# A change to a kernel

A Trainium2 kernel in raw Bass. Each change is traced through the code before it is run; then its result is given, and at the end why.

## The inputs

From the reference program:

~~~python
D_MODEL = 1024
BATCH = 1
SEQ = 256
DEPTH = 1
D_MIX = D_MODEL
ATTN_HEADS = 8
HEAD_DIM = 64
D_ATTN = ATTN_HEADS * HEAD_DIM
CONV_GROUPS = 8
D_CONV = D_MIX - D_ATTN
CONV_WIDTH = 3
IDX_HEADS = 8
IDX_DIM = 64
MAX_TOPK = 256
Q_BLOCK = 128
PEER_HEADS = 8
PEER_KEYS = 128
PEER_EXPERTS = PEER_KEYS * PEER_KEYS
PEER_HALF = 128
PEER_QDIM = 2 * PEER_HALF
PEER_TOPK = 16
EPS = 1e-6
SPLITS = [D_ATTN, D_ATTN, D_ATTN, D_CONV, D_CONV, D_CONV, IDX_HEADS * IDX_DIM, IDX_DIM, IDX_HEADS]
D_IN = sum(SPLITS)
DEPTH_2 = 2
N_Q_HEADS = 8
N_KV_HEADS = 2
ATTN_WIDTH = N_Q_HEADS * HEAD_DIM
KV_WIDTH = N_KV_HEADS * HEAD_DIM
WINDOW = 128
ATTN_BLOCK = 128
GMLP_GROUPS = 4
GMLP_GROUP_DIM = 128
GMLP_WIDTH = GMLP_GROUPS * GMLP_GROUP_DIM
CHUNK = 128
SPLITS_2 = (ATTN_WIDTH, KV_WIDTH, KV_WIDTH, ATTN_WIDTH,
          GMLP_WIDTH, GMLP_WIDTH, GMLP_WIDTH, D_MODEL, D_MODEL)
IN_WIDTH = sum(SPLITS_2)
ALPHA = (2 * DEPTH_2) ** 0.25
BETA = (8 * DEPTH_2) ** -0.25
LN_EPS = 1e-5
def setup_inputs(seed=0):
    out = dict(first_inputs(seed))
    for name, value in second_inputs(seed + 1).items():
        if name != "x":
            out[name + "_2"] = value
    return out
def setup_inputs(seed=0):
    import zlib
    import numpy as np
    out = dict(_drawn_inputs(seed))
    spreads = {}
    factors = {'norm2_w': 3.552,
     'q_norm_w': 8.0,
     'k_norm_w': 8.0,
     'conv_b': 8.0,
     'attn_out_norm_w': 4.049,
     'conv_out_norm_w': 4.512,
     'b_in_2': 8.0,
     'attn_sinks_2': 58.396,
     'gmlp_ln_g_2': 64.0,
     'gmlp_ln_b_2': 64.0,
     'b_spatial_2': 29.177,
     'b_out_2': 3.041}
    for name, (base, spread) in spreads.items():
        noise = np.random.default_rng([zlib.crc32(name.encode()), seed]).standard_normal(out[name].shape)
        drawn = base * np.exp(spread * noise) if base else spread * noise
        out[name] = __import__('jax').numpy.asarray(drawn.astype(out[name].dtype))
    for name, factor in factors.items():
        out[name] = (out[name] * factor).astype(out[name].dtype)
    return out
~~~

## The kernel

This version passes the check below. Parts that the changes do not touch are left out, as marked.

~~~python
from collections import namedtuple
from contextlib import ExitStack
import concourse.bass as bass
from concourse import mybir
ALU = mybir.AluOpType
ACT = mybir.ActivationFunctionType
AX = mybir.AxisListType.X
F32 = mybir.dt.float32
F32R = mybir.dt.float32r
I32 = mybir.dt.int32
U32 = mybir.dt.uint32
P = 128
T = 256
NT = T // P
D = 1024
KC = D // P
HEADS, DH = 8, 64
HC = HEADS * DH // P
# ... lines 19 to 21 left out
EXPERT_HEADS, KEYS, PICKS = 8, 128, 16
# ... lines 23 to 38 left out
N1W, N2W, B_ADA, CONV_W, CONV_B, ATT_W, CNV_W, Q_W, K_W, COLS = 0, 8, 16, 64, 76, 80, 84, 88, 89, 90
# ... lines 40 to 43 left out
UNITS_1 = halves("iq") + [("idx", 0, 136, KC)]
# ... lines 45 to 48 left out
def queries_of(h):
    return ("wq", h * 2 * KEYS, 2 * KEYS, KC)
def keys_of(h):
    return ("sub", h * 2 * KEYS, 4 * KEYS, 1)
# ... lines 53 to 101 left out
class Chain:
    def __init__(self, eng, sem, spare=None):
        self.eng, self.sem, self.base, self.n, self.spare = eng, sem, 0, 0, spare
# ... lines 105 to 107 left out
    def wait(self, back=0):
# ... lines 109 to 111 left out
    def link(self, ins):
        self.mark(ins)
        self.wait()
# ... lines 115 to 120 left out
def build(nc, a, out):
    ctx = ExitStack()
    with ctx:
        def sb(name, shape, dt=F32):
            return ctx.enter_context(nc.sbuf_tensor(name, shape, dt))
        def sem(name):
            return ctx.enter_context(nc.semaphore(name))
# ... lines 128 to 133 left out
        xT = sb("xT", [P, KC, T])
        hT = sb("hT", [P, KC, T])
        work = sb("work", [P, 8192])
        wsT = sb("wsT", [P, LAYERS * 4, P])
        pq = sb("pq", [P, 2, 2, T])
        sink = sb("sink", [P, LAYERS, HEADS])
        cols = sb("cols", [P, COLS])
        lcol = sb("lcol", [P, LAYERS, LCOLS])
        mod = sb("mod", [P, 48])
        gain = sb("gain", [P, KC])
        eps = sb("eps", [P, 2])
        ident = sb("ident", [P, P])
        ones = sb("ones", [P, P])
        mean = sb("mean", [P, P])
        blk = sb("blk", [P, P])
        rstd = sb("rstd", [P, T])
# ... lines 150 to 168 left out
        sq = r1.take(KC * T).rearrange("p (c t) -> p c t", t=T)
# ... lines 170 to 189 left out
        s_all = w2.take(NT * EXPERT_HEADS * 2 * KEYS).rearrange("p (g k) -> p g k", k=2 * KEYS)
# ... lines 191 to 209 left out
        weight = [w3.take(PICKS) for _ in range(2)]
# ... lines 211 to 242 left out
        aux = ctx.enter_context(nc.psum_tensor("aux", [P, 6, 512], F32))
        peer_sum = [aux[:, 2 + 2 * t:4 + 2 * t, :].rearrange("p b n -> p (b n)") for t in range(NT)]
        h2_tok = [pj[:, :, :].rearrange("p b n -> p (b n)"), aux[:, 0:2, :].rearrange("p b n -> p (b n)")]
# ... lines 246 to 253 left out
        squares = sem("squares")
        sums = sem("sums")
        h_weighted, rstd_ready, mod_ready = sem("h_weighted"), sem("rstd_ready"), sem("mod_ready")
        std_ready = sem("std_ready")
        h_ready = sem("h_ready")
        h_scaled = sem("h_scaled")
# ... lines 260 to 262 left out
        h_split, mix_hi, mix_split = sem("h_split"), sem("mix_hi"), sem("mix_split")
        xh_ready, x_split = sem("xh_ready"), sem("x_split")
        y_hi, y_split, merged_hi, merged_split = sem("y_hi"), sem("y_split"), sem("merged_hi"), sem("merged_split")
        taken_act, taken_dve = sem("taken_act"), sem("taken_dve")
        idx_raw, idx_relu, idx_score, idx_causal, keep_ready = (
            sem("idx_raw"), sem("idx_relu"), sem("idx_score"), sem("idx_causal"), sem("keep_ready"))
        qk_sq, qk_sum, qk_std, qk_ready = sem("qk_sq"), sem("qk_sum"), sem("qk_std"), sem("qk_ready")
        u_ready, conv_y, conv_sq, conv_sum, conv_std, conv_done = (
            sem("u_ready"), sem("conv_y"), sem("conv_sq"), sem("conv_sum"), sem("conv_std"), sem("conv_done"))
        def at(l, per, k):
            return k if l is None else l * per + k
        names = ("logits", "negmax", "probs", "p_turned", "p_out", "summed", "y_ready",
                 "y_sq", "y_std", "y_turned", "y_done", "sink_in", "sink_exp")
# ... lines 276 to 281 stand in the diff
        routed, gate_exp, dotted, dots_act, weighted, diag_ready = (
            sem("routed"), sem("gate_exp"), sem("dotted"), sem("dots_act"), sem("weighted"), sem("diag_ready"))
        pair_loaded = [sem(f"pair_loaded{s}") for s in range(SLOTS)]
        pair_used = sem("pair_used")
        x_ready = sem("x_ready")
        bias_iota, bias_lin, bias_ready = sem("bias_iota"), sem("bias_lin"), sem("bias_ready")
        vn_ready, vn_std, vn_stat = sem("vn_ready"), sem("vn_std"), sem("vn_stat")
        mixed, yg_ready, gated = sem("mixed"), sem("yg_ready"), sem("gated")
# ... lines 290 to 299 left out
        def seats(banks):
            out, m = [], 0
            for b, n in enumerate(banks):
# ... lines 303 to 307 left out
        def chunk_out(m, l=None, width=T):
            b, j, _, _ = (SEATS_1 if l is None else SEATS_2)[m]
            return pj[:, b % 2, j * T:j * T + width]
# ... lines 311 to 332 left out
        def bank_free(pe, m, l=None):
            own, at_ = (OWN_1, SEATS_1) if l is None else (OWN_2, SEATS_2)
            b, j, first, _ = at_[m]
# ... lines 336 to 344 left out
        def w_wait(eng, n, l=None):
            if l is None:
                eng.wait_ge(w_loaded[n % RING], 16 * (n // RING + 1))
            else:
                eng.wait_ge(w_loaded[(N1 + n) % RING], l * (16 * N2 // RING) + 16 * ((N1 + n) // RING + 1))
        def w_slot(n, l=None):
            _, _, width, chunks = (UNITS_1 if l is None else UNITS_2)[n]
            s = n % RING if l is None else (N1 + n) % RING
            return wring[:, s, 0:chunks * width].rearrange("p (k n) -> p k n", n=width)
# ... lines 354 to 364 left out
        def split_hi(eng, n, l=None):
            plan, span = (PIECES_1, 0) if l is None else (PIECES_2, SPAN_2)
            if plan[n].column == 0 or (l is not None and HI_2[n - 1] != HI_2[n]):
                w_wait(eng, plan[n].unit, l)
# ... lines 369 to 377 left out
            if l is None or HI_2[n] == "a":
                nc.scalar.copy(parts(n, l)[0], piece_of_unit(n, l)).then_inc(w_hi["a"], 1)
# ... lines 380 to 417 left out
        def _(sp):
            sp.dma_start(xT[:, :, :], a["xT"].rearrange("c p t -> p c t")).then_inc(x_loaded, 16)
# ... lines 420 to 429 left out
            for n, (name, at, width, chunks) in enumerate(UNITS_1):
                if n >= RING:
# ... lines 432 to 436 left out
                    elif UNITS_1[was][0] == "wq":
                        sp.wait_ge(queries, UNITS_1[was][1] // P + 2)
                    else:
                        sp.wait_ge(expert_scores, UNITS_1[was][1] // (2 * KEYS) + 2)
# ... lines 441 to 444 left out
            sp.wait_ge(queries, 2 * EXPERT_HEADS)
            sp.wait_ge(expert_scores, EXPERT_HEADS)
# ... lines 447 to 465 left out
            sp.dma_start(out.rearrange("c p t -> p c t"), xT[:, :, :]).then_inc(stored, 16)
            sp.wait_ge(stored, 16)
        @block.gpsimd
        def _(pool):
            chain = Chain(pool, pool_chain)
            spare = pool_spare
            pool.memset(eps[:, 0:1], RMS_EPS).then_inc(const_ready, 1)
            pool.memset(eps[:, 1:2], LN_EPS).then_inc(const_ready, 1)
            pool.memset(ones[:, :], 1.0).then_inc(const_ready, 1)
            pool.memset(mean[:, :], 1.0 / D).then_inc(const_ready, 1)
# ... lines 476 to 486 left out
            for c in range(KC):
                pool.wait_ge(h_weighted, c + 1)
                pool.tensor_tensor(hT[:, c, :], hT[:, c, :], rstd[:, :], ALU.mult).then_inc(h_scaled, 1)
# ... lines 490 to 502 left out
            for c in range(HC):
                pool.wait_ge(taken_act, base + 4 + c + 1)
                pool.tensor_tensor(u[:, c, 2:], u[:, c, 2:], cc[:, c, :], ALU.mult).then_inc(u_ready, 1)
# ... lines 506 to 522 left out
            with pool.Fori(0, LAYERS) as l:
# ... lines 524 to 527 left out
                pool.wait_ge(taken_dve, l * D2 + D1)
# ... lines 529 to 537 left out
        def _(act):
            chain = Chain(act, act_chain)
            act.dma_start(cbc, a["c"].partition_broadcast(P).rearrange("p o d -> p (o d)")).then_inc(c_loaded, 16)
            act.dma_start(cols[:, :], a["cols"]).then_inc(cols_loaded, 16)
# ... lines 542 to 544 left out
            for c in range(KC):
                nc.scalar.activation(sq[:, c, :], xT[:, c, :], ACT.Square).then_inc(squares, 1)
            act.wait_ge(cols_loaded, 16)
            for c in range(KC):
                nc.scalar.activation(hT[:, c, :], xT[:, c, :], ACT.Copy, scale=cols[:, N1W + c:N1W + c + 1]).then_inc(h_weighted, 1)
            act.wait_ge(const_ready, 2)
            act.wait_ge(sums, 1)
            nc.scalar.activation(rstd[:, :], aux[:, 0, 0:T], ACT.Sqrt, bias=eps[:, 0:1], scale=1.0 / D).then_inc(std_ready, 1)
# ... lines 553 to 558 left out
            for c in range(KC):
                if 2 * c == UNIT_0_AFTER:
                    round_to(2)
                act.wait_ge(h_scaled, c + 1)
# ... lines 563 to 565 left out
                ins.then_inc(h_ready, 1)
# ... lines 567 to 572 left out
            def take(dst, func=ACT.Copy, l=None, width=T, sq_to=None, **kw):
# ... lines 574 to 576 left out
                if sq_to is not None:
                    nc.scalar.activation(sq_to, chunk_out(m, l, width), ACT.Square).then_inc(qk_sq, 1)
                nc.scalar.activation(dst, chunk_out(m, l, width), func, **kw).then_inc(taken_act, 1)
# ... lines 580 to 586 left out
            for b in range(6):
                act.wait_ge(idx_raw, b + 1)
                dst = relu[0][:, b * 512:(b + 1) * 512] if b < 2 else relu[1][:, (b - 2) * 512:(b - 1) * 512]
                nc.scalar.activation(dst, aux[:, b, :], ACT.Relu).then_inc(idx_relu, 1)
# ... lines 591 to 598 left out
            def qk_root(n):
                for b in range(2):
                    act.wait_ge(qk_sum, 2 * n + b + 1)
                    nc.scalar.activation(sq[:, 4 * n + 2 * b:4 * n + 2 * b + 2, :].rearrange("p c t -> p (c t)"),
                                         aux[:, 2 * n + b, :], ACT.Sqrt, bias=eps[:, 0:1], scale=1.0 / DH).then_inc(qk_std, 1)
# ... lines 604 to 617 left out
            def p_out(s, buf, t, l=None):
                for k in range(t + 1):
                    for hh in range(2):
                        b = 2 * t + 2 * k + hh
                        act.wait_ge(s["p_turned"], at(l, 6, b + 1))
                        nc.scalar.copy(probs_T(buf, t, k)[:, 4 * hh:4 * hh + 4, :].rearrange("p h q -> p (h q)"), aux[:, b, :]) \
# ... lines 624 to 629 left out
            nc.scalar.activation(warm[:, :], eps[:, 0:1], ACT.Sqrt)
# ... lines 631 to 637 left out
            for c in range(HC):
                act.wait_ge(conv_y, c + 1)
                nc.scalar.activation(sq[:, c, :], cc[:, c, :], ACT.Square).then_inc(conv_sq, 1)
            for t in range(NT):
                act.wait_ge(att1["y_sq"], t + 1)
                nc.scalar.activation(ystat[:, t, 1:2], ystat[:, t, 0:1], ACT.Sqrt, bias=eps[:, 0:1], scale=1.0 / 512) \
                    .then_inc(att1["y_std"], 1)
            act.wait_ge(conv_sum, 1)
            nc.scalar.activation(rstd[:, :], aux[:, 4, 0:T], ACT.Sqrt, bias=eps[:, 0:1], scale=1.0 / 512).then_inc(conv_std, 1)
            for t in range(NT):
                ts = slice(t * P, (t + 1) * P)
                act.wait_ge(att1["y_turned"], t + 1)
                for c in range(HC):
                    nc.scalar.activation(yaT[:, c, ts], aux[:, 2 + t, c * P:(c + 1) * P], ACT.Copy,
                                         scale=cols[:, ATT_W + c:ATT_W + c + 1]).then_inc(att1["y_done"], 1)
                act.wait_ge(att1["y_done"], (t + 1) * HC)
                nc.scalar.copy(xh[:, 0:HC, ts], yaT[:, :, ts]).then_inc(mix_hi, 1)
# ... lines 655 to 679 stand in the diff
            for h in range(AHEAD + 1):
                score_query(h)
                score_out(h)
                if h:
                    gate_exps(h - 1)
            for g in range(NT * EXPERT_HEADS):
                for k, (first, size) in enumerate(groups_of(g)):
                    some = slice(first, first + size)
                    act.wait_ge(dotted, g * PICKS + first + size)
                    nc.scalar.activation(act_dots[g % 2][:, some], dots[g % 2][:, some], ACT.Gelu_apprx_tanh).then_inc(dots_act, 1)
                    act.wait_ge(weighted, GROUPS_BEFORE[g] + k + 1)
                    for j in range(first, first + size):
                        if g:
                            act.wait_ge(pair_used, (g - 1) * PICKS + j + 1)
                        nc.scalar.activation(diag[:, j, :], ident[:, :], ACT.Copy, scale=weight[g % 2][:, j:j + 1]).then_inc(diag_ready, 1)
                    h = g + AHEAD + 1
                    if h < EXPERT_HEADS and k == 1:
                        score_query(h)
                    if h < EXPERT_HEADS and k == 2:
                        score_out(h)
                if g + AHEAD < NT * EXPERT_HEADS:
# ... lines 701 to 703 left out
            act.wait_ge(routed, NT * EXPERT_HEADS)
            act.dma_start(lnv.rearrange("p l k f -> p (l k f)"),
                          a["lnv"].partition_broadcast(P).rearrange("p o d -> p (o d)")).then_inc(late_loaded, 16)
            def input_hi(l):
                for c in range(KC):
                    act.wait_ge(x_ready, l * KC + (c + 1))
                    nc.scalar.copy(xh[:, c, :], xT[:, c, :]).then_inc(xh_ready, 1)
            input_hi(0)
            with act.Fori(0, LAYERS) as l:
# ... lines 713 to 747 left out
                for t in range(NT):
                    act.wait_ge(vn_stat, l * NT + (t + 1))
                    nc.scalar.activation(mv[:, t, 1:2], mv[:, t, 1:2], ACT.Sqrt, bias=eps[:, 1:2]).then_inc(vn_std, 1)
# ... lines 751 to 760 left out
                for c in range(HC):
                    nc.scalar.copy(xh[:, c, :], ya2T[:, c, :]).then_inc(y_hi, 1)
# ... lines 763 to 766 left out
                for c in range(HC):
                    nc.scalar.copy(xh[:, HC + c, :], ug[:, c, :]).then_inc(y_hi, 1)
                for n in range(46, 52, 2):
                    round_to(n, l)
                for c in range(KC):
                    if c % 2 == 0:
                        round_to(52 + c, l)
                    if c < HC:
                        act.wait_ge(gated, l * KC + (c + 1))
                        nc.scalar.copy(xh[:, c, :], sga[:, c, :]).then_inc(merged_hi, 1)
                for c in range(HC, KC):
                    act.wait_ge(gated, l * KC + (c + 1))
                    nc.scalar.copy(xh[:, c, :], sga[:, c, :]).then_inc(merged_hi, 1)
# ... lines 780 to 782 left out
                for c in range(KC):
                    act.wait_ge(centred, l * KC + (c + 1))
                    nc.scalar.activation(sq2[:, c, :], res[:, c, :], ACT.Square).then_inc(centred_sq, 1)
                act.wait_ge(variances, l + 1)
                nc.scalar.activation(rstd[:, :], aux[:, 1, 0:T], ACT.Sqrt, bias=eps[:, 1:2]).then_inc(ln_std, 1)
                for c in range(KC):
                    act.wait_ge(ln_scaled, l * KC + (c + 1))
                    nc.scalar.activation(xT[:, c, :], res[:, c, :], ACT.Identity, bias=col(LNB + c)).then_inc(x_ready, 1)
                input_hi(l + 1)
        @block.tensor
        def _(pe):
            mm = nc.tensor.matmul
            chunk = [0]
            piece = [0]
            def next_pieces(n, l=None):
                first = piece[0]
# ... lines 799 to 806 left out
            def input_parts(ready, count, at=0):
                seen = set()
                def chunk_parts(k):
                    if k not in seen:
                        pe.wait_ge(ready, count(k))
                        seen.add(k)
                    return xh[:, at + k, :], xl[:, at + k, :]
                return chunk_parts
            def whole(x, n, l=None, between=None, done=1):
                for _ in range(n):
                    hi, lo = parts(next_pieces(1, l), l)
                    chunks = hi.shape[1]
                    m = chunk[0]
                    chunk[0] += 1
                    bank_free(pe, m, l)
                    for k in range(chunks):
                        ins = by_parts(chunk_out(m, l), (hi[:, k, :], lo[:, k, :]), x(k), k == 0, k == chunks - 1)
                        if between:
                            between(k)
                    ins.then_inc(proj, done)
# ... lines 827 to 843 left out
            for c in range(KC):
                pe.wait_ge(squares, c + 1)
                ins = mm(aux[:, 0, 0:T], ones[:, :], sq[:, c, :], start=(c == 0), stop=(c == KC - 1))
            ins.then_inc(sums, 1)
# ... lines 848 to 851 left out
            w_wait(pe, 2)
# ... lines 853 to 886 left out
            def turn_p(s, buf, l=None):
                for t in range(NT):
                    pe.wait_ge(s["probs"], at(l, NT * HEADS, (t + 1) * HEADS))
                    for k in range(t + 1):
                        for h in range(HEADS):
                            b = 2 * t + 2 * k + h // 4
                            ins = nc.tensor.transpose(aux[:, b, (h % 4) * P:(h % 4 + 1) * P], probs(buf, t, h)[:, k * P:(k + 1) * P], ident[:, :])
                            if h % 4 == 3:
                                ins.then_inc(s["p_turned"], 1)
            def sum_v(s, buf, v, l=None):
                for t in range(NT):
                    pe.wait_ge(s["p_out"], at(l, 6, 2 if t == 0 else 6))
                    for h in range(HEADS):
                        for k in range(t + 1):
                            ins = mm(aux[:, t, h * DH:(h + 1) * DH], probs_T(buf, t, k)[:, h, :], v(h, k), start=(k == 0), stop=(k == t))
                    ins.then_inc(s["summed"], 1)
            def turn_y(s, y, l=None):
                for t in range(NT):
                    pe.wait_ge(s["y_ready"], at(l, NT, t + 1))
                    for c in range(HC):
                        ins = nc.tensor.transpose(aux[:, 2 + t, c * P:(c + 1) * P], y[:, t, c * P:(c + 1) * P], ident[:, :])
# ... lines 908 to 910 left out
            pe.wait_ge(qk_std, 4)
            logits(att1, q1, k1)
            whole(h_in, 4)
            whole(h_in, 4)
            turn_p(att1, p_buf)
            sum_v(att1, pt_buf, lambda h, k: v1[:, k, head1(h) * DH:(head1(h) + 1) * DH])
            for c in range(HC):
                pe.wait_ge(conv_sq, c + 1)
                ins = mm(aux[:, 4, 0:T], ones[:, :], sq[:, c, :], start=(c == 0), stop=(c == HC - 1))
# ... lines 920 to 930 stand in the diff
                ins.then_inc(h2_turned, 1)
            def score_query(h):
# ... lines 933 to 943 stand in the diff
                w_wait(pe, n)
                w = w_slot(n)
# ... lines 946 to 952 stand in the diff
                ins.then_inc(expert_scores, 1)
            def sum_pair(t, n):
                pe.wait_ge(diag_ready, n + 1)
                for c in range(KC):
# ... lines 957 to 965 stand in the diff
            for g in range(NT * EXPERT_HEADS):
                if g == EXPERT_HEADS - AHEAD - 1:
                    pe.wait_ge(scores_out, EXPERT_HEADS)
                    turn_h2(1)
                for k, (first, size) in enumerate(groups_of(g)):
                    for j in range(first, first + size):
                        sum_pair(g // EXPERT_HEADS, g * PICKS + j)
                    h = g + AHEAD + 1
                    if h < EXPERT_HEADS and k == 1:
                        score_query(h)
                    if h < EXPERT_HEADS and k == 2:
                        score_keys(h)
            with pe.Fori(0, LAYERS) as l:
# ... lines 979 to 982 left out
                x = input_parts(x_split, lambda k: l * KC + (k + 1))
                whole(x, 4, l)
                whole(x, 1, l)
# ... lines 986 to 990 left out
                for t in range(NT):
                    ts = slice(t * P, (t + 1) * P)
                    for k in range(KC):
                        by_parts(chunk_out(m, l)[:, ts], [z[:, ts] for z in x(k)], (hi[:, k, :], lo[:, k, :]), k == 0, False)
                    ins = mm(chunk_out(m, l)[:, ts], ones[0:1, :], bias_row(RV, P), start=False, stop=True)
# ... lines 996 to 1006 left out
                for t in range(NT):
                    pe.wait_ge(vn_ready, l * NT + (t + 1))
                    for g in range(4):
                        o = aux[:, 4 + t, g * P:(g + 1) * P]
                        mm(o, vg[:, t, g * P:(g + 1) * P], wsT[:, bass.ds(l * 4 + g, 1), :].rearrange("p o t -> p (o t)"), start=True, stop=False)
                        ins = mm(o, ones[0:1, :], bias_row(RSP + g * P, P), start=False, stop=True)
                    ins.then_inc(mixed, 1)
                whole(x, 8, l)
                whole(input_parts(y_split, lambda k: l * 2 * HC + (k + 1)), KC, l)
                whole(input_parts(y_split, lambda k: l * 2 * HC + (HC + k + 1), HC), KC, l)
                merged = input_parts(merged_split, lambda k: l * KC + (k + 1))
                for c in range(0, KC + 2, 2):
                    if c < KC:
                        whole(merged, 2, l)
                    for k in range(max(c - 2, 0), c):
                        pe.wait_ge(taken_dve, l * D2 + (D1 + 2 * KC + k + 1))
                        ins = mm(aux[:, 0, 0:T], mean[:, :], res[:, k, :], start=(k == 0), stop=(k == KC - 1))
                ins.then_inc(means, 1)
                for c in range(KC):
                    pe.wait_ge(centred_sq, l * KC + (c + 1))
                    ins = mm(aux[:, 1, 0:T], mean[:, :], sq2[:, c, :], start=(c == 0), stop=(c == KC - 1))
                ins.then_inc(variances, 1)
        @block.vector
        def _(dve):
# ... lines 1031 to 1033 left out
            def ada_dots(lo, hi):
                for n in range(lo, hi):
                    dve.wait_ge(ada_loaded[n % ADA_RING], 16 * (n // ADA_RING + 1))
                    tile = ada[:, n % ADA_RING, :]
                    v.tensor_tensor_reduce(tile, tile, cbc, 1.0, 0.0, ALU.mult, ALU.add,
                                           mod[:, ada_column(n):ada_column(n) + 1]).then_inc(ada_used, 1)
            def ada_bias(lo, hi):
                dve.wait_ge(ada_used, hi)
                chain.link(v.tensor_tensor(mod[:, lo:hi], mod[:, lo:hi], cols[:, B_ADA + lo:B_ADA + hi], ALU.add))
            def ada_tiles(lo, hi):
                ada_dots(lo, hi)
# ... lines 1045 to 1057 stand in the diff
            def low_to(n, l=None):
                for k in range(lowered[0], n):
                    split_lo(dve, "d", k, l)
                lowered[0] = n
            def h_low(c):
                dve.wait_ge(h_ready, c + 1)
                v.tensor_tensor(xl[:, c, :], hT[:, c, :], full(xh[:, c, :]), ALU.subtract).then_inc(h_split, 1)
            dve.wait_ge(const_ready, 3)
            for c in range(KC):
                ada_dots(2 * c, 2 * c + 2)
                if c == 2:
                    dve.wait_ge(std_ready, 1)
                    v.reciprocal(rstd[:, :], rstd[:, :]).then_inc(rstd_ready, 1)
                dve.wait_ge(ada_used, 2 * c + 2)
                v.tensor_scalar(gain[:, c:c + 1], mod[:, KC + c:KC + c + 1], cols[:, B_ADA + KC + c:B_ADA + KC + c + 1], ones[:, 0:1],
                                ALU.add, ALU.add).then_inc(mod_ready, 1)
                v.tensor_tensor(mod[:, c:c + 1], mod[:, c:c + 1], cols[:, B_ADA + c:B_ADA + c + 1], ALU.add).then_inc(mod_ready, 1)
# ... lines 1075 to 1082 left out
            for h in range(HEADS):
                for t in range(NT):
                    dve.wait_ge(idx_relu, 2 * t + h // (4 >> t) + 1)
                    w, r = iw[:, t, head1(h):head1(h) + 1], probs(relu, t, h)
                    if h == 0:
                        chain.mark(v.tensor_scalar(score[t], r, w, None, ALU.mult))
# ... lines 1089 to 1091 left out
            for t in range(NT):
                chain.wait(back=1 - t)
                v.tensor_scalar(score[t], score[t], IDX_SCALE, None, ALU.mult).then_inc(idx_score, 1)
# ... lines 1095 to 1106 left out
            for t in range(NT):
                chain.wait(back=1 - t)
                v.tensor_scalar(keep[t], keep[t], 1.0, -MASKED, ALU.subtract, ALU.mult).then_inc(keep_ready, 1)
            for n, (z, w) in enumerate(((qn, Q_W), (kn, K_W))):
# ... lines 1111 to 1114 left out
                v.scalar_tensor_tensor(z, z, cols[:, w:w + 1], r, ALU.mult, ALU.mult).then_inc(qk_ready, 1)
# ... lines 1116 to 1127 left out
            for t in range(NT):
                mask_logits(att1, p_buf, lambda t, h: keep[t], t)
                v.tensor_scalar(smax[:, t, :], smax[:, t, :], -1.0, None, ALU.mult).then_inc(att1["negmax"], 1)
# ... lines 1131 to 1148 left out
            for c in range(HC):
                dve.wait_ge(taken_act, base + 8 + c + 1)
                chain.wait(back=HC - 1 - c)
                v.tensor_tensor(cc[:, c, :], cc[:, c, :], cb[:, c, :], ALU.mult).then_inc(conv_y, 1)
            for t in range(NT):
                dve.wait_ge(att1["probs"], (t + 1) * HEADS)
                chain.link(over_sums(att1, ytok, t))
                v.tensor_tensor_reduce(p_buf[t][:, 0:512], ytok[:, t, :], ytok[:, t, :], 1.0, 0.0, ALU.mult, ALU.add,
# ... lines 1157 to 1159 left out
            for t in range(NT):
                dve.wait_ge(att1["y_std"], t + 1)
                chain.link(v.reciprocal(ystat[:, t, 1:2], ystat[:, t, 1:2]))
                v.tensor_scalar(ytok[:, t, :], ytok[:, t, :], ystat[:, t, 1:2], None, ALU.mult).then_inc(att1["y_ready"], 1)
            dve.wait_ge(conv_std, 1)
            chain.link(v.reciprocal(rstd[:, :], rstd[:, :]))
            for c in range(HC):
                v.scalar_tensor_tensor(cc[:, c, :], cc[:, c, :], cols[:, CNV_W + c:CNV_W + c + 1], rstd[:, :], ALU.mult, ALU.mult) \
                    .then_inc(conv_done, 1)
            for t in range(NT):
                ts = slice(t * P, (t + 1) * P)
                dve.wait_ge(mix_hi, t + 1)
                v.tensor_tensor(xl[:, 0:HC, ts], yaT[:, :, ts], full(xh[:, 0:HC, ts]), ALU.subtract).then_inc(mix_split, 1)
            for c in range(HC):
                dve.wait_ge(mix_hi, NT + c + 1)
                v.tensor_tensor(xl[:, HC + c, :], cc[:, c, :], full(xh[:, HC + c, :]), ALU.subtract).then_inc(mix_split, 1)
            late = 4 * KC
            ada_dots(3 * KC + ADA_RING, late)
            for c in range(KC):
                if c in (2, 4):
# ... lines 1180 to 1191 stand in the diff
            def top16(*lists):
                n = len(lists)
                for half in range(2):
                    hs = slice(8 * half, 8 * half + 8)
                    for k, (src, rest, values, index) in enumerate(lists):
                        if half:
                            chain.wait(back=2 * (n - 1) - k)
                        chain.mark(v.max(values[:, hs], rest if half else src))
                    for k, (src, rest, values, index) in enumerate(lists):
                        chain.wait(back=n - 1 + (k if half == 0 else 0))
                        chain.mark(v.max_index(index[:, hs], values[:, hs], rest if half else src))
                        if half == 0:
# ... lines 1204 to 1210 stand in the diff
                                           half_top[:, 0, :].unsqueeze(2).broadcast_to([P, PICKS, PICKS]),
                                           half_top[:, 1, :].unsqueeze(1).broadcast_to([P, PICKS, PICKS]), ALU.add))
                if g:
                    dve.wait_ge(gate_exp, g)
                top16((combo, combo_left, top, pos))
                chain.mark(v.tensor_scalar(negtop, top[:, 0:1], -1.0, None, ALU.mult))
            def route_experts(g):
                chain.mark(v.tensor_scalar(place[:, 0, :], pos, 4, None, ALU.logical_shift_right))
                chain.link(v.tensor_scalar(place[:, 1, :], pos, PICKS - 1, None, ALU.bitwise_and))
                rows_ = hit.rearrange("p s k n -> p (s k) n")
                chain.link(v.tensor_tensor(rows_, count16[:, :].unsqueeze(1).broadcast_to([P, 2 * PICKS, PICKS]),
                                           flat2(place).unsqueeze(2).broadcast_to([P, 2 * PICKS, PICKS]), ALU.is_equal))
                chain.link(v.tensor_tensor(hit, hit, half_idx.unsqueeze(2).broadcast_to([P, 2, PICKS, PICKS]), ALU.mult))
                chain.link(v.tensor_reduce(flat2(picked), rows_, AX, ALU.add))
                if g >= EXPERTS:
                    dve.wait_ge(pair_used, (g - EXPERTS + 1) * PICKS)
                v.scalar_tensor_tensor(expert[g % EXPERTS], picked[:, 0, :], float(KEYS), picked[:, 1, :], ALU.mult, ALU.add).then_inc(routed, 1)
# ... lines 1228 to 1231 left out
            def dot(g, j):
                n = g * PICKS + j
                dve.wait_ge(pair_loaded[n % SLOTS], 16 * (n // SLOTS + 1))
                row = pair(n)[:, 0:D]
                v.tensor_tensor_reduce(row, row, h2_tok[g // EXPERT_HEADS], 1.0, 0.0, ALU.mult, ALU.add,
                                       dots[g % 2][:, j:j + 1]).then_inc(dotted, 1)
            def weigh(g, k, first, size):
                some = slice(first, first + size)
                dve.wait_ge(dots_act, GROUPS_BEFORE[g] + k + 1)
                v.scalar_tensor_tensor(weight[g % 2][:, some], act_dots[g % 2][:, some], gate_inv[g % EXPERTS], gate[g % EXPERTS][:, some],
                                       ALU.mult, ALU.mult).then_inc(weighted, 1)
            def join(t):
                for c in range(KC):
                    x = xT[:, c, t * P:(t + 1) * P]
                    ins = v.scalar_tensor_tensor(x, peer_sum[t][:, c * P:(c + 1) * P], mod[:, 5 * KC + c:5 * KC + c + 1], x, ALU.mult, ALU.add)
# ... lines 1247 to 1250 left out
            for g in range(NT * EXPERT_HEADS):
# ... lines 1252 to 1256 left out
                for k, (first, size) in enumerate(groups_of(g)):
# ... lines 1258 to 1267 left out
                    elif g == NT * EXPERT_HEADS - 1 and k == 2:
                        dve.wait_ge(bias_iota, 1)
                        for h in range(HEADS):
                            v.tensor_scalar(bias8[:, h, :], distance, -(2.0 ** -(h + 1)) / ATT_SCALE, None, ALU.mult).then_inc(bias_lin, 1)
                if g == EXPERT_HEADS + 1:
                    dve.wait_ge(pair_used, EXPERT_HEADS * PICKS)
# ... lines 1274 to 1276 left out
            with dve.Fori(0, LAYERS) as l:
# ... lines 1278 to 1288 left out
                for c in range(KC):
                    dve.wait_ge(xh_ready, l * KC + (c + 1))
                    v.tensor_tensor(xl[:, c, :], xT[:, c, :], full(xh[:, c, :]), ALU.subtract).then_inc(x_split, 1)
# ... lines 1292 to 1298 left out
                for t in range(NT):
# ... lines 1300 to 1302 left out
                    v.tensor_scalar(smax[:, t, :], smax[:, t, :], -1.0, None, ALU.mult).then_inc(att2["negmax"], 1)
                    dve.wait_ge(att2["negmax"], l * NT + (t + 1))
                    v.tensor_tensor(ssink[:, t, :], smax[:, t, :], sk, ALU.add).then_inc(att2["sink_in"], 1)
# ... lines 1306 to 1323 left out
                for t in range(NT):
                    ts = slice(t * P, (t + 1) * P)
# ... lines 1326 to 1328 left out
                for t in range(NT):
                    ts = slice(t * P, (t + 1) * P)
# ... lines 1331 to 1338 left out
                for c in range(2 * KC):
# ... lines 1340 to 1342 left out
                    v.tensor_tensor(gate_, chunk_out(m, l), gate_, ALU.mult).then_inc(taken_dve, 1)
                    if c >= KC:
                        dve.wait_ge(taken_dve, l * D2 + (D1 + c + 1))
                        v.tensor_tensor(sga[:, c % KC, :], sga[:, c % KC, :], gate_, ALU.add).then_inc(gated, 1)
# ... lines 1347 to 1351 left out
                for c in range(KC):
# ... lines 1353 to 1357 left out
                    v.scalar_tensor_tensor(res[:, c, :], chunk_out(m, l), col(BOUT + c), xb[:, c, :], ALU.add, ALU.add).then_inc(taken_dve, 1)
                dve.wait_ge(means, l + 1)
                for c in range(KC):
                    v.tensor_tensor(res[:, c, :], res[:, c, :], aux[:, 0, 0:T], ALU.subtract).then_inc(centred, 1)
                dve.wait_ge(ln_std, l + 1)
                chain.link(v.reciprocal(rstd[:, :], rstd[:, :]))
                for c in range(KC):
                    v.scalar_tensor_tensor(res[:, c, :], res[:, c, :], col(LNG + c), rstd[:, :], ALU.mult, ALU.mult).then_inc(ln_scaled, 1)
            chain.leave(LAYERS)
def kernel(**inputs):
# ... lines 1368 to 1380 left out
    part = {n: w_in[:, 512 * i:512 * i + 512] for i, n in enumerate(["q", "k", "v", "cb", "cc", "cx", "iq"])}
# ... lines 1382 to 1420 left out
~~~

## The check

Each version is built for the chip and then run in the instruction-level simulator with its race detector on. The run must end, and the outputs must be finite and agree with the reference within bounds. A version can fail by a data race, a semaphore race, a deadlock, NaN or inf, wrong values, a read of memory that it has not written, or a refusal by the build. The simulator fills memory that was never written with NaN and refuses most reads of bytes that still belong to an earlier tile. The race detector takes semaphore waits and drains, with what follows from them, as order. Queue order serves between TensorE's matmuls and transposes, except in the row-tile case below; on another engine it does not order a compute instruction's write after an earlier compute instruction's read, whatever the distance. It also counts as data races, when nothing orders them, two engines on one PSUM bank and 32-partition quadrant, reads included; two matmuls from different row tiles of one tiling mode into one bank and quadrant; and two Pool instructions in which different Q7 cores both read or both write the same 16 partitions, the cores being counted from each operand's start partition. A wait on an engine's compute instruction covers its earlier compute instructions. Most reads of SBUF or PSUM bytes last written under another tensor's name are refused, padding included.

## Change 1, to the kernel above

~~~diff
--- before.py
+++ after.py
@@ -276,6 +276,8 @@
         att1 = {s: sem(f"att1_{s}") for s in names}
         att2 = {s: sem(f"att2_{s}") for s in names}
         queries, queries_out = sem("queries"), sem("queries_out")
+        early_added, early_query, early_query_out, early_scores, early_scores_out = (
+            sem("early_added"), sem("early_query"), sem("early_query_out"), sem("early_scores"), sem("early_scores_out"))
         expert_scores, scores_out = sem("expert_scores"), sem("scores_out")
         late_loaded = sem("late_loaded")
         h2_turned = sem("h2_turned")
@@ -655,25 +657,43 @@
             for c in range(HC):
                 act.wait_ge(conv_done, c + 1)
                 nc.scalar.copy(xh[:, HC + c, :], cc[:, c, :]).then_inc(mix_hi, 1)
-            for c in range(KC):
+            halves_ = [slice(t * P, (t + 1) * P) for t in range(NT)]
+            for c in range(KC - 1):
                 act.wait_ge(taken_dve, c + 1)
                 nc.scalar.activation(sq[:, c, :], xT[:, c, :], ACT.Square).then_inc(squares, 1)
                 if c in (1, 3):
                     round_to(c + 34)
-            act.wait_ge(sums, 2)
-            nc.scalar.activation(rstd[:, :], aux[:, 5, 0:T], ACT.Sqrt, bias=eps[:, 0:1], scale=1.0 / D).then_inc(std_ready, 1)
-            for c in range(KC):
-                act.wait_ge(h_scaled, KC + c + 1)
-                nc.scalar.activation(hT[:, c, :], hT[:, c, :], ACT.Identity, bias=mod[:, 3 * KC + c:3 * KC + c + 1]).then_inc(h_ready, 1)
+            act.wait_ge(early_added, 1)
+            nc.scalar.activation(sq[:, KC - 1, 0:P], xT[:, KC - 1, 0:P], ACT.Square).then_inc(squares, 1)
+            act.wait_ge(taken_dve, KC)
+            nc.scalar.activation(sq[:, KC - 1, P:T], xT[:, KC - 1, P:T], ACT.Square).then_inc(squares, 1)
+            for t, ts in enumerate(halves_):
+                act.wait_ge(sums, 2 + t)
+                nc.scalar.activation(rstd[:, ts], aux[:, 5, ts], ACT.Sqrt, bias=eps[:, 0:1], scale=1.0 / D).then_inc(std_ready, 1)
+            def shift(t):
+                for c in range(KC):
+                    act.wait_ge(h_scaled, (1 + t) * KC + c + 1)
+                    h = hT[:, c, halves_[t]]
+                    nc.scalar.activation(h, h, ACT.Identity, bias=mod[:, 3 * KC + c:3 * KC + c + 1]).then_inc(h_ready, 1)
             def score_query(h):
+                ts = slice(P if h == 0 else 0, T)
                 for s in range(2):
                     act.wait_ge(queries, 2 * h + s + 1)
                     if h >= 2:
                         act.wait_ge(expert_scores, h - 1)
-                    nc.scalar.copy(pq[:, h % 2, s, :], aux[:, 4 + s, 0:T]).then_inc(queries_out, 1)
+                    nc.scalar.copy(pq[:, h % 2, s, ts], aux[:, 4 + s, ts]).then_inc(queries_out, 1)
             def score_out(h):
                 act.wait_ge(expert_scores, h + 1)
-                nc.scalar.copy(s_all[:, h::EXPERT_HEADS, :], aux[:, h % 2, :].rearrange("p (n k) -> p n k", n=NT)).then_inc(scores_out, 1)
+                first = 1 if h == 0 else 0
+                nc.scalar.copy(s_all[:, h + first * EXPERT_HEADS::EXPERT_HEADS, :],
+                               aux[:, h % 2, first * 2 * KEYS:].rearrange("p (n k) -> p n k", k=2 * KEYS)).then_inc(scores_out, 1)
+            shift(0)
+            for s in range(2):
+                act.wait_ge(early_query, s + 1)
+                nc.scalar.copy(pq[:, 0, s, 0:P], aux[:, 4 + s, 0:P]).then_inc(early_query_out, 1)
+            act.wait_ge(early_scores, 1)
+            nc.scalar.copy(s_all[:, 0, :], aux[:, 0, 0:2 * KEYS]).then_inc(early_scores_out, 1)
+            shift(1)
             def gate_exps(g):
                 act.wait_ge(routed, g + 1)
                 nc.scalar.activation(gate[g % EXPERTS], top, ACT.Exp, bias=negtop, accum_out=gate_sum[g % EXPERTS]).then_inc(gate_exp, 1)
@@ -920,11 +940,13 @@
             ins.then_inc(conv_sum, 1)
             turn_y(att1, ytok)
             whole(input_parts(mix_split, lambda k: max(k + 1 + NT - HC, NT)), KC)
-            for c in range(KC):
+            for c in range(KC - 1):
                 pe.wait_ge(squares, KC + c + 1)
-                ins = mm(aux[:, 5, 0:T], ones[:, :], sq[:, c, :], start=(c == 0), stop=(c == KC - 1))
-            ins.then_inc(sums, 1)
-            pe.wait_ge(h_ready, 2 * KC)
+                mm(aux[:, 5, 0:T], ones[:, :], sq[:, c, :], start=(c == 0), stop=False, skip_group_check=True)
+            for t in range(NT):
+                pe.wait_ge(squares, 2 * KC + t)
+                mm(aux[:, 5, t * P:(t + 1) * P], ones[:, :], sq[:, KC - 1, t * P:(t + 1) * P], start=False, stop=True,
+                   skip_group_check=True).then_inc(sums, 1)
             def turn_h2(t):
                 for c in range(KC):
                     ins = nc.tensor.transpose(h2_tok[t][:, c * P:(c + 1) * P], hT[:, c, t * P:(t + 1) * P], ident[:, :])
@@ -933,11 +955,12 @@
                 n = UNITS_1.index(queries_of(h))
                 w_wait(pe, n)
                 w = w_slot(n)
+                ts = slice(P if h == 0 else 0, T)
                 for s in range(2):
                     if h:
                         pe.wait_ge(queries_out, 2 * h + s - 1)
                     for k in range(KC):
-                        ins = mm(aux[:, 4 + s, 0:T], w[:, k, s * P:(s + 1) * P], hT[:, k, :], start=(k == 0), stop=(k == KC - 1))
+                        ins = mm(aux[:, 4 + s, ts], w[:, k, s * P:(s + 1) * P], hT[:, k, ts], start=(k == 0), stop=(k == KC - 1))
                     ins.then_inc(queries, 1)
             def score_keys(h):
                 n = UNITS_1.index(keys_of(h - h % 2))
@@ -946,7 +969,7 @@
                 pe.wait_ge(queries_out, 2 * h + 2)
                 if h >= 2:
                     pe.wait_ge(scores_out, h - 1)
-                for t in range(NT):
+                for t in range(1 if h == 0 else 0, NT):
                     for s in range(2):
                         ins = mm(aux[:, h % 2, (2 * t + s) * KEYS:(2 * t + s + 1) * KEYS], pq[:, h % 2, s, t * P:(t + 1) * P],
                                  w[:, 0, (2 * (h % 2) + s) * KEYS:(2 * (h % 2) + s + 1) * KEYS], start=True, stop=True)
@@ -957,9 +980,26 @@
                     ins = mm(peer_sum[t][:, c * P:(c + 1) * P], pair(n)[:, D + c * P:D + (c + 1) * P], diag[:, n % PICKS, :],
                              start=(n % (EXPERT_HEADS * PICKS) == 0 and c % 4 == 0), stop=False, skip_group_check=True)
                 ins.then_inc(pair_used, 1)
+            def early_scores_of_head_0():
+                w_wait(pe, UNITS_1.index(queries_of(0)))
+                w = w_slot(UNITS_1.index(queries_of(0)))
+                for s in range(2):
+                    for k in range(KC):
+                        if s == 0:
+                            pe.wait_ge(h_ready, KC + k + 1)
+                        ins = mm(aux[:, 4 + s, 0:P], w[:, k, s * P:(s + 1) * P], hT[:, k, 0:P], start=(k == 0), stop=(k == KC - 1))
+                    ins.then_inc(early_query, 1)
+                n = UNITS_1.index(keys_of(0))
+                w_wait(pe, n)
+                for s in range(2):
+                    pe.wait_ge(early_query_out, s + 1)
+                    ins = mm(aux[:, 0, s * KEYS:(s + 1) * KEYS], pq[:, 0, s, 0:P], w_slot(n)[:, 0, s * KEYS:(s + 1) * KEYS], start=True, stop=True)
+                ins.then_inc(early_scores, 1)
+            early_scores_of_head_0()
+            turn_h2(0)
+            pe.wait_ge(h_ready, 3 * KC)
             score_query(0)
             score_keys(0)
-            turn_h2(0)
             for h in range(1, AHEAD + 1):
                 score_query(h)
                 score_keys(h)
@@ -1045,13 +1085,15 @@
                 ada_bias(lo, hi)
             def part(n):
                 return mod[:, n * KC:(n + 1) * KC]
-            def norm(n, weight, scale):
-                chain.link(v.tensor_scalar(gain[:, :], part(scale), 1.0, None, ALU.add))
-                chain.link(v.tensor_tensor(gain[:, :], gain[:, :], cols[:, weight:weight + KC], ALU.mult))
-                dve.wait_ge(std_ready, n + 1)
-                chain.link(v.reciprocal(rstd[:, :], rstd[:, :]))
-                for c in range(KC):
-                    v.scalar_tensor_tensor(hT[:, c, :], xT[:, c, :], gain[:, c:c + 1], rstd[:, :], ALU.mult, ALU.mult).then_inc(h_scaled, 1)
+            def second_norm():
+                chain.link(v.tensor_scalar(gain[:, :], part(4), 1.0, None, ALU.add))
+                chain.link(v.tensor_tensor(gain[:, :], gain[:, :], cols[:, N2W:N2W + KC], ALU.mult))
+                for t in range(NT):
+                    ts = slice(t * P, (t + 1) * P)
+                    dve.wait_ge(std_ready, 2 + t)
+                    chain.link(v.reciprocal(rstd[:, ts], rstd[:, ts]))
+                    for c in range(KC):
+                        v.scalar_tensor_tensor(hT[:, c, ts], xT[:, c, ts], gain[:, c:c + 1], rstd[:, ts], ALU.mult, ALU.mult).then_inc(h_scaled, 1)
             dve.wait_ge(c_silu, 1)
             dve.wait_ge(cols_loaded, 16)
             lowered = [0]
@@ -1180,12 +1222,20 @@
                     low_to(33 + c)
                 m = M1 - KC + c
                 chunk_wait(dve, m)
-                v.scalar_tensor_tensor(xT[:, c, :], chunk_out(m), mod[:, 2 * KC + c:2 * KC + c + 1], xT[:, c, :], ALU.mult, ALU.add) \
-                    .then_inc(taken_dve, 1)
-                ada_dots(late + c, late + c + 1)
+                if c < KC - 1:
+                    v.scalar_tensor_tensor(xT[:, c, :], chunk_out(m), mod[:, 2 * KC + c:2 * KC + c + 1], xT[:, c, :], ALU.mult, ALU.add) \
+                        .then_inc(taken_dve, 1)
+                    ada_dots(late + c, late + c + 1)
+                else:
+                    for t in range(NT):
+                        ts = slice(t * P, (t + 1) * P)
+                        v.scalar_tensor_tensor(xT[:, c, ts], chunk_out(m)[:, ts], mod[:, 2 * KC + c:2 * KC + c + 1], xT[:, c, ts], ALU.mult, ALU.add) \
+                            .then_inc(taken_dve if t else early_added, 1)
+            ada_dots(late + KC - 1, late + KC)
             ada_bias(3 * KC, 5 * KC)
+            dve.wait_ge(early_added, 1)
             dve.wait_ge(taken_dve, KC)
-            norm(1, N2W, 4)
+            second_norm()
             ada_tiles(5 * KC, 6 * KC)
             def flat2(ap):
                 return ap.rearrange("p s k -> p (s k)")
@@ -1204,7 +1254,10 @@
                             chain.mark(v.match_replace(rest, values[:, hs], src, LOW))
                 chain.wait()
             def route_halves(g):
-                dve.wait_ge(scores_out, min(g, EXPERT_HEADS - 1) + 1)
+                if g == 0:
+                    dve.wait_ge(early_scores_out, 1)
+                else:
+                    dve.wait_ge(scores_out, min(g, EXPERT_HEADS - 1) + 1)
                 top16(*[(s_all[:, g, s * KEYS:(s + 1) * KEYS], s_left[:, s, :], half_top[:, s, :], half_idx[:, s, :]) for s in range(2)])
             def route_pairs(g):
                 chain.link(v.tensor_tensor(combo.rearrange("p (k n) -> p k n", n=PICKS),
~~~

### Trace

1. The hunks in order.
- Semaphores: five added, `early_added`, `early_query`, `early_query_out`, `early_scores`, `early_scores_out`.
- ACT: squares of chunk 7 split by token half. The Sqrt into `rstd` is split by half and reads `aux[:, 5, ts]` (bank 5). The bias step becomes `shift(t)`. `score_query(0)` and `score_out(0)` handle the second half only, and early copies to `pq` and `s_all[:, 0, :]` are added.
- PE: the sum of squares gets a last chunk in two column halves of bank 5, each incrementing `sums`. An early head-0 query goes to banks 4 and 5 and early scores to bank 0. `turn_h2(0)` moves ahead of `score_query(0)`.
- DVE: `norm` becomes `second_norm` by halves. The last residual add is split over `early_added` and `taken_dve`. `route_halves(0)` waits on `early_scores_out`.

2. Counts on `squares`. The first norm gives 8. The second gives 7 (chunks 0 to 6), then 1 for chunk 7 columns 0:128, then 1 for columns 128:256, so the final value is 17. PE waits 9..15 for c = 0..6, then `2 * KC + t` = 16 and 17. All are reachable, and all increments come from ACT in program order.

3. Counts on `sums`. The first norm gives 1 and the two halves give 2 and 3. ACT waits `2 + t` = 2 and 3. `std_ready` goes 1, 2, 3 and DVE waits 2 and 3. The values match.

4. Accumulation bits in bank 5. The c = 0 matmul has `start=True` over `aux[:, 5, 0:T]`, which clears the bank's bits and sets those of 256 columns. Chunks 1..6 add. Both half matmuls use `start=False` on columns whose bits are set, so they add too. Chunk 7 reaches each half exactly once, so the values are right.

5. Does anything keep ACT off bank 5 while PE is still writing it? PE issues two matmuls:
- t=0: after `pe.wait_ge(squares, 16)`, writes `aux[:, 5, 0:128]`, `sums` to 2.
- t=1: after `pe.wait_ge(squares, 17)`, writes `aux[:, 5, 128:256]`, `sums` to 3.
ACT issues square (7, first half), square (7, second half), then `act.wait_ge(sums, 2)` and a Sqrt reading `aux[:, 5, 0:128]`, then `act.wait_ge(sums, 3)` and the second Sqrt.

6. Order between the t=0 Sqrt and the t=1 matmul. From matmul to Sqrt: the Sqrt waits only for 2, which is the t=0 matmul. The t=1 matmul is later on PE, so that wait does not cover it. From Sqrt to matmul: the t=1 matmul waits for `squares` 17, raised by an ACT instruction ahead of the Sqrt, and it waits for nothing the Sqrt raises (`std_ready`). Neither direction is ordered. The columns are disjoint, but 128 columns of fp32 are 512 bytes, so columns 0:256 lie within one 2 KiB bank, and both accesses span all 128 partitions. The Trainium skill's PSUM page states that a TensorE write and a ScalarE read on one bank and quadrant collide even at disjoint columns. The check counts that as a data race. Before the change a single `sums` wait followed the last matmul of the bank.

7. Could the t=1 matmul be forced to end first by another wait? Its chain is the DVE add of the second half (`taken_dve` 8), then the ACT square, then `squares` 17. At best it may start when that square completes, while the Sqrt, which stands behind that square on ACT's queue, also needs the t=0 matmul to be done. If the t=0 matmul finishes late, the two follow closely on PE, and the Sqrt is released just as t=1 runs. Nothing closes this pair.

8. The early query. PE writes bank 4, then bank 5 with `start=True`. For s = 0 it waits `h_ready` 9..16, raised by `shift(0)`, which sits after both Sqrts on ACT. A wait on ACT's instruction covers its earlier ones, so the bank 5 reads are finished before this overwrite. `h_scaled` waits are 9..16 and 17..24, against 8 from Pool plus 16 from DVE. These match.

9. Bank 4 and 5 reuse by `score_query(0)`. PE passed `early_query_out` 1 and 2 inside the early function, so the ACT copies are done before columns 128:256 are written. Bank 0: `score_keys(0)` waits `queries_out` 2, raised after the early scores copy on ACT's queue, so that read is covered.

10. Shapes. `s_all[:, 8::8, :]` out of 16 groups has one group, and `aux[:, 0, 256:]` rearranged with k = 256 gives n = 1. For h > 0, n = 2 on both sides. `pq[:, 0, s, 0:128]` is written early and `128:256` later, and every read of a half follows its wait. `s_all[:, 0, :]` is written by the early copy and read by DVE after `early_scores_out` 1.

11. DVE's split add. `xT[:, 7, 0:128]` is read by ACT after `early_added` 1, while DVE then writes columns 128:256, which is disjoint SBUF. The chunk's PSUM is touched there by DVE alone. `second_norm` follows waits on `early_added` 1 and `taken_dve` 8, which close its reads of `xT`. DVE's reciprocal of `rstd[:, 0:128]` may overlap the ACT write of `rstd[:, 128:256]`, which is also disjoint.

12. Deadlock. ACT `shift(0)` needs DVE's first half, which needs `std_ready` 2. PE early needs `shift(0)` and `early_query_out`. ACT's `shift(1)` follows `early_scores`, which PE raises without needing `shift(1)`. There is no cycle.

13. Weighing. The remaining additions hold in the printed lines. The bank 5 overlap of the t=0 Sqrt with the t=1 matmul has no ordering edge in either direction. It is met before any of the early head-0 work, and the detector judges it by order, not by luck of timing. The values themselves would be right and the run would not hang, so the forecast is a data race on a PSUM bank.

Verdict before the run: it fails with a data race (chance of passing: 4 in 100).

### Result

The version failed with a data race.

~~~text
PsumBankConflict: PSUM bank conflict (core 0): Activation READ(aux) and the earlier PE WRITE(aux) both use PSUM bank 7, partitions 0-31, and nothing orders them: the earlier instruction is PE instruction #1017 and engine Activation is only synchronized with PE instructions through #1016.
Prior Instruction I-4831 :  PE Matmult wait:S[squares]>=17 out=[dt.float32@aux_set+2688:[[3072, 128], [1, 128]]] in=[dt.float32@rows_set+8064:[[16384, 128], [1, 128]], dt.float32@ones_set:[[128, 128], [1, 128]]] start_tensor_calc=False stop_tensor_calc=True tile_size=(128, 128) tile_position=(0, 0)  update:S[sums]++1
Current Instruction I-2086 : ACT Activation wait:S[sums]>=2 out=[dt.float32@rstd_set:[[256, 128], [1, 128]]] in=[dt.float32@aux_set+2560:[[3072, 128], [1, 128]], dt.float32@eps_set:[[2, 128], [1, 1]], 0.0009765625, 0] func=ActivationFunctionType.Sqrt  update:S[std_ready]++1
~~~

## Trying a fix

Step 6 already found it. The PE write I-4831 (`squares` >= 17, `aux_set+2688`) is the t=1 matmul. The Activation read I-2086 (`sums` >= 2, `aux_set+2560`) is the t=0 Sqrt. Raising `squares` to 17 after that Sqrt orders them.

~~~diff
--- before.py
+++ after.py
@@ -664,9 +664,7 @@
                 if c in (1, 3):
                     round_to(c + 34)
-            act.wait_ge(early_added, 1)
-            nc.scalar.activation(sq[:, KC - 1, 0:P], xT[:, KC - 1, 0:P], ACT.Square).then_inc(squares, 1)
-            act.wait_ge(taken_dve, KC)
-            nc.scalar.activation(sq[:, KC - 1, P:T], xT[:, KC - 1, P:T], ACT.Square).then_inc(squares, 1)
             for t, ts in enumerate(halves_):
+                act.wait_ge(taken_dve if t else early_added, KC if t else 1)
+                nc.scalar.activation(sq[:, KC - 1, ts], xT[:, KC - 1, ts], ACT.Square).then_inc(squares, 1)
                 act.wait_ge(sums, 2 + t)
                 nc.scalar.activation(rstd[:, ts], aux[:, 5, ts], ACT.Sqrt, bias=eps[:, 0:1], scale=1.0 / D).then_inc(std_ready, 1)
~~~

The second square now follows the t=0 Sqrt on ACT, so the PE wait for `squares` 17 covers that read of bank 5. The Sqrt needs only `sums` 2, raised after `squares` 16, and DVE reaches `taken_dve` 8 without ACT's Sqrt, so no cycle arises. All final counts stay. Later bank reuse is ordered by the early waits. The remaining risk is a fault in the other additions that touches left-out lines. Chance of passing: 88 in 100.

The patched version passed the check.

The run confirms that the reordered ACT lines close the race and that the rest passes the check; it was not run on a chip. The patch cures the fault: the halves keep their shared bank, and the t=0 Sqrt no longer waits behind `taken_dve` 8. It gives up the overlap of that Sqrt with the second half's matmul, which was the race itself; the square and the Sqrt share ACT's queue in both versions. A `pe.wait_ge(std_ready, 2)` before the t=1 matmul would also order the pair.

## Why change 1 failed

The deciding rule is that bank and quadrant count, not columns. The Trainium skill's PSUM page states it and the check applies it. Before the change a single `act.wait_ge(sums, 2)` waited for the last sum matmul into the bank. A chip can be harmed: the page measured PSUM_COLLISION and wrong reads for a TensorE write against a ScalarE read at disjoint columns when they overlap.

The trace in hindsight. The forecast before the first run was right. Step 6 decided it. The counts hold: `squares` 8+7+1+1=17, `sums` 2 and 3, and the `h_ready` waits 9 to 16. The failing run stopped at this pair, so it settled nothing about the early head-0 work of steps 8 to 12. The patched version leaves that work as the change wrote it and passed, which bears out those steps under this check. Two of its orders run through other instructions: `h_ready` 16 follows DVE's residual adds through `h_scaled` and DVE's own waits on `early_added` and `taken_dve`, and the wait for `queries_out` 2 covers the early scores copy because that copy is earlier on ACT, as step 9 says. No second fault showed.

To carry over. When one PSUM accumulation is split by columns so that another engine can read the first part early, check that no later matmul can still write the same bank and quadrant during that read; disjoint columns do not separate them, so the later matmul must wait for the read, the reader must wait for the last matmul, or the parts need different banks or quadrants.
